# A change to a kernel

A Trainium2 kernel in raw Bass. Each change is traced through the code before it is run; then its result is given, and at the end why.

## The inputs

From the reference program:

~~~python
D_MODEL = 1024
BATCH = 1
SEQ = 512
DEPTH = 1
DEC_BATCH = 8
DEC_SEQ = 8
PAST_LEN = 4096
PAGE_SIZE = 128
MIX_WIDTH = D_MODEL
SGU_WIDTH = MIX_WIDTH // 2
CONV_WIDTH = MIX_WIDTH - SGU_WIDTH
SGU_HEADS = 4
SGU_HEAD_DIM = SGU_WIDTH // SGU_HEADS
CHUNK = 128
CONV_K = 31
MEM_TOKENS = 256
X_HEADS = 4
X_HEAD_DIM = D_MODEL // X_HEADS
FFN_DIM = 4 * D_MODEL
IN_COLS = 2 * SGU_WIDTH + 2 * CONV_WIDTH
EPS = 1e-6
kernel_name = 'hymba_sgu_conformer_macaron_decoder_step'
_drawn_inputs = setup_inputs
def setup_inputs(seed: int = 0) -> dict:
    key = jax.random.key(seed)
    ks = iter(jax.random.split(key, 48))
    def nrm(shape, scale):
        return jax.random.normal(next(ks), shape, jnp.float32) * scale
    def gain(shape):
        return 1.0 + nrm(shape, 0.02)
    L = DEPTH
    d = D_MODEL
    return {
        'x_prompt': nrm((BATCH, SEQ, d), 1.0),
        'x_sample': nrm((DEC_BATCH, DEC_SEQ, d), 1.0),
        'mem_prompt': nrm((BATCH, MEM_TOKENS, d), 1.0),
        'cache_mem_k': nrm((L, DEC_BATCH, MEM_TOKENS, X_HEADS, X_HEAD_DIM), 1.0),
        'cache_mem_v': nrm((L, DEC_BATCH, MEM_TOKENS, X_HEADS, X_HEAD_DIM), 1.0),
        'state_conv': nrm((L, DEC_BATCH, CONV_K - 1, CONV_WIDTH), 0.5),
        'ffn1_g_pre': gain((L, d)),
        'ffn1_w_gate': nrm((L, d, FFN_DIM), d ** -0.5),
        'ffn1_w_up': nrm((L, d, FFN_DIM), d ** -0.5),
        'ffn1_w_down': nrm((L, FFN_DIM, d), FFN_DIM ** -0.5),
        'ffn1_g_post': gain((L, d)),
        'mix_g_pre': gain((L, d)),
        'mix_w_in': nrm((L, d, IN_COLS), d ** -0.5),
        'sgu_ln_g': gain((L, SGU_WIDTH)),
        'sgu_ln_b': nrm((L, SGU_WIDTH), 0.02),
        'sgu_w_s': nrm((L, SGU_HEADS, CHUNK, CHUNK), CHUNK ** -0.5),
        'sgu_b_s': 1.0 + nrm((L, SGU_HEADS, CHUNK), 0.02),
        'conv_w': nrm((L, CONV_K, CONV_WIDTH), CONV_K ** -0.5),
        'conv_b': nrm((L, CONV_WIDTH), 0.02),
        'conv_ln_g': gain((L, CONV_WIDTH)),
        'conv_ln_b': nrm((L, CONV_WIDTH), 0.02),
        'mix_w_out': nrm((L, MIX_WIDTH, d), MIX_WIDTH ** -0.5),
        'mix_g_post': gain((L, d)),
        'mem_g': gain((L, d)),
        'xattn_g_pre': gain((L, d)),
        'xattn_w_q': nrm((L, d, X_HEADS * X_HEAD_DIM), d ** -0.5),
        'xattn_w_k': nrm((L, d, X_HEADS * X_HEAD_DIM), d ** -0.5),
        'xattn_w_v': nrm((L, d, X_HEADS * X_HEAD_DIM), d ** -0.5),
        'xattn_w_o': nrm((L, X_HEADS * X_HEAD_DIM, d), (X_HEADS * X_HEAD_DIM) ** -0.5),
        'xattn_g_post': gain((L, d)),
        'ffn2_g_pre': gain((L, d)),
        'ffn2_w_gate': nrm((L, d, FFN_DIM), d ** -0.5),
        'ffn2_w_up': nrm((L, d, FFN_DIM), d ** -0.5),
        'ffn2_w_down': nrm((L, FFN_DIM, d), FFN_DIM ** -0.5),
        'ffn2_g_post': gain((L, d)),
    }
def setup_inputs(seed=0):
    import zlib
    import numpy as np
    out = dict(_drawn_inputs(seed))
    spreads = {}
    factors = {'ffn1_g_pre': 3.885,
     'ffn1_g_post': 5.909,
     'sgu_ln_g': 8.091,
     'sgu_ln_b': 8.57,
     'sgu_b_s': 4.702,
     'conv_b': 4.197,
     'conv_ln_g': 7.084,
     'conv_ln_b': 8.0,
     'mix_g_post': 4.064,
     'mem_g': 2.911,
     'xattn_g_pre': 4.992,
     'xattn_g_post': 18.973,
     'ffn2_g_pre': 28.985,
     'ffn2_g_post': 47.087}
    for name, (base, spread) in spreads.items():
        noise = np.random.default_rng([zlib.crc32(name.encode()), seed]).standard_normal(out[name].shape)
        drawn = base * np.exp(spread * noise) if base else spread * noise
        out[name] = __import__('jax').numpy.asarray(drawn.astype(out[name].dtype))
    for name, factor in factors.items():
        out[name] = (out[name] * factor).astype(out[name].dtype)
    return out
~~~

## The kernel

This version passes the check below. Parts that the changes do not touch are left out, as marked.

~~~python
from contextlib import ExitStack
import concourse.bass as bass
from concourse import mybir
F32 = mybir.dt.float32
F32R = mybir.dt.float32r
ACT = mybir.ActivationFunctionType
ALU = mybir.AluOpType
AX_X = mybir.AxisListType.X
ds = bass.ds
PARTS = 2
PDT = F32R
PRODUCTS = [(0, 0), (0, 1), (1, 0)]
P = 128
D = 1024
KT = D // P
FFN = 4096
SEQ = 512
NB = 8
DEC = 8
T = SEQ + NB * DEC
HALF = T // 2
FOLD = T // 4
BLOCKS = FFN // D
# ... lines 24 to 31 left out
GLU_S = LEFT + SEQ
GLU_W = GLU_S + NB * (LEFT + DEC)
EPS = 1e-6
TT = 5
JOBS_PER_BLOCK = 3 * KT
SLABS_PER_BLOCK = JOBS_PER_BLOCK // 2
GROUPS = 8
KH = KT // 2
RAW = 2
# ... lines 41 to 46 stand in the diff
        self.jobs = 0
        self.aux = {}
        self.base = {}
    def job_run(self, name, count):
        self.base[name] = (self.jobs, self.n)
        self.jobs += count
        self.n += count
    def use(self, *names):
        for name in names:
            self.aux[name] = (len(self.aux), self.n)
            self.n += 1
def make_plan():
    pl = Plan()
    pl.use("x0", "x1", "gains", "x2", "x3", "x4", "convw", "spatial", "pre1")
    pl.job_run("ffn1", BLOCKS * JOBS_PER_BLOCK)
    pl.use("post1", "pre2")
    pl.job_run("glu0", 4)
    pl.use("state0", "state1", "mem0", "mem1")
    pl.job_run("glu1", 4)
    pl.use("rcol")
# ... lines 67 to 69 left out
    pl.use("vt0")
    pl.job_run("k2", 2)
    pl.job_run("sv2", 1)
    pl.use("vt1")
    pl.job_run("sv3", 1)
    pl.use("vt2")
    pl.job_run("u0", 1)
    pl.use("vt3")
# ... lines 78 to 82 left out
    pl.use("cmean", "glu", "sg0", "sg1", "cvar", "sg2", "sg3")
    pl.job_run("v4", 4)
    pl.job_run("out", 8)
    pl.use("vtok0", "post2", "vtok1", "ktok0", "ktok1", "pre3")
    pl.job_run("q", 8)
    for i in range(4):
        pl.use(f"sc{i}")
        for b in (2 * i, 2 * i + 1):
            pl.use(f"kta{b}", f"ktb{b}")
            if b:
                pl.use(f"ss{b - 1}")
        if i:
            pl.use(f"pt{i - 1}")
    pl.use("pt3", "ss7", "pv0", "pv1", "pv2", "sprob", *[f"pv{o}" for o in range(3, 8)], "pvs", "pvt")
# ... lines 97 to 104 stand in the diff
    pl = make_plan()
    y_prompt, y_sample, mem_k_o, mem_v_o, cs_p, cs_s, cv_p, cv_s = out
    w2 = {n: a[n].rearrange("l r c -> (l r) c") for n in (
        "ffn1_w_gate", "ffn1_w_up", "ffn1_w_down", "ffn2_w_gate", "ffn2_w_up", "ffn2_w_down", "mix_w_in",
        "mix_w_out", "xattn_w_q", "xattn_w_k", "xattn_w_v", "xattn_w_o")}
    x_p = a["x_prompt"].rearrange("b s d -> (b s) d")
    x_s = a["x_sample"].rearrange("b s d -> (b s) d")
    ck = a["cache_mem_k"].rearrange("l b m h d -> (l b) m (h d)")
    cv = a["cache_mem_v"].rearrange("l b m h d -> (l b) m (h d)")
    ctx = ExitStack()
    with ctx:
# ... lines 116 to 132 left out
        def sem(name):
            return ctx.enter_context(nc.semaphore(name))
        ident = sb("ident", [P, P])
        ones = sb("ones", [P, P])
        epst = sb("epst", [P, 3])
# ... lines 138 to 140 left out
        bd = sb("bd", [NB * DEC, 4, NB * DEC])
        bsb = sb("bsb", [P, 4, P])
        osm = sb("osm", [P, CW])
        gsm = sb("gsm", [P, CT, NB * DEC])
# ... lines 145 to 150 left out
        vrs, rc = small[:, 80:85], small[:, 85:90]
        h = sb("h", [P, KT, T])
        raw = sb("raw", [P, RAW, KT, 256])
        rr = views("region_r", [("R", [P, T], F32), ("acc", [P, T], F32)], [("part", [P, 4, HALF], F32)])
        rw = views("region_w", [("wp", [P, 2, PARTS, KT, P], PDT), ("kT", [P, KT, MEM], F32), ("vtok", [P, MT, D], F32)],
                   [("wu", [P, 7, PARTS, KH, P], PDT), ("q13", [P, 2, KH, P], F32)],
                   [("wp_", [P, 2, PARTS, KT, P], PDT), ("b12", [P, PARTS, KH, HALF], PDT)],
                   [("wpv", [P, 2, PARTS, KT, P], PDT), ("v5", [P, MT, D], F32)],
# ... lines 159 to 161 left out
        R, acc, part = (rr[k] for k in ("R", "acc", "part"))
        wp, kT, vtok, wu, q13, b12, memT, v5 = (rw[k] for k in ("wp", "kT", "vtok", "wu", "q13", "b12", "memT", "v5"))
        above = PARTS * KT * T
        ra = views("region_a", [("nb", [P, 7, PARTS, KH, HALF], PDT)], [("n", [P, PARTS, KT, T], PDT)],
                   [("pT", [P, 8, SEQ], F32), ("kts", [P, 2, KT, MEM], F32)],
                   [("pT_", [P, 8, SEQ], F32), ("vx", [P, 2, MT, D], F32)],
# ... lines 168 to 170 left out
                   [("a0", [P, above], F32), ("xin", [P, TT, D], F32)],
                   [("a1", [P, above], F32), ("sv", [P, TT, SGW], F32), ("glu", [P, CT, GLU_W], F32)],
                   [("a2", [P, above], F32), ("memraw", [P, MT, D], F32)],
                   [("a3", [P, above], F32), ("kring", [P, 3, MT, D], F32)],
                   [("a4", [P, above], F32), ("ytok", [P, TT, D], F32)])
        rm = views("region_mid", [("mid", [P, PARTS, KT, T], PDT)], [("ktok", [P, MT, D], F32)],
                   [("prob", [P, 2, HEADS, MEM], F32), ("k3", [P, MT, D], F32), ("qs", [P, KT, 2, 4 * 40], F32)],
                   [("taps0", [P, NB, DEC, TAPS], F32), ("spare0", [P, 4 * T - TAPS * NB * DEC], F32),
                    ("lng", [P, SGW], F32), ("lnb", [P, SGW], F32), ("straw", [120, 2, CW], F32),
                    ("taps1", [P, NB, DEC, TAPS], F32), ("spare1", [P, 8 * T - 2 * SGW - 2 * CW - TAPS * NB * DEC], F32)])
# ... lines 181 to 183 left out
        rt = views("region_t", [("sq", [P, 2, T], F32), ("sil", [P, 2, T], F32)],
# ... lines 185 to 191 left out
        xin, memraw, sv, glu, kring, ytok = (ra[k] for k in ("xin", "memraw", "sv", "glu", "kring", "ytok"))
        sq, sil, psm, os_ = (rt[k] for k in ("sq", "sil", "psm", "os"))
# ... lines 194 to 198 left out
        memjunk = sil[:, :, :].rearrange("p a b -> p (a b)")[:, 0:D]
        gate_c, up_c = sq, sil
        def square_of(t):
            return (sq, sil)[t // 2 % 2][:, t % 2]
# ... lines 203 to 207 left out
        ROOTS = {"plain": (1.0, 0), "half": (4.0, 1), "query": (float(D // HEADS), 2)}
        GAINS = ["ffn1_g_pre", "ffn1_g_post", "mix_g_pre", "mix_g_post", "mem_g", "xattn_g_pre",
                 "xattn_g_post", "ffn2_g_pre", "ffn2_g_post"]
        gain = {name: [gvec[:, 8 * i + t:8 * i + t + 1] for t in range(KT)] for i, name in enumerate(GAINS)}
# ... lines 212 to 222 left out
        def weights(J):
            if down_index(J) == THIRD:
                return third_down
            for name, place in NORMED.items():
                i = J - pl.base[name][0]
                if i in (1, 4):
                    return place
# ... lines 230 to 242 left out
        slot_free = [sem(f"slot_free{i}") for i in range(4)]
        job_done = sem("job_done")
        filled = sem("filled")
        loaded = [sem(f"loaded{i}") for i in range(RAW)]
        whi, wlo = sem("whi"), sem("wlo")
        ld_small, ld_cw, ld_ws, ld_bs, ld_ln, ld_st = (sem(f"ld_{x}") for x in ("small", "cw", "ws", "bs", "ln", "st"))
        ld_rest = sem("ld_rest")
        ld_mem, ld_xs, ld_bd = sem("ld_mem"), sem("ld_xs"), sem("ld_bd")
        ld_x = [sem(f"ld_x{i}") for i in range(4)]
        ld_k = [sem(f"ld_k{i}") for i in range(4)]
        ld_v = [sem(f"ld_v{i}") for i in range(6)]
        id_set, const_set, masked, bd_zero, glu_zero, eps_set = (
            sem(x) for x in ("id_set", "const_set", "masked", "bd_zero", "glu_zero", "eps_set"))
        mem_sq, mem_rt, mem_rs, mem_n = (sem(x) for x in ("mem_sq", "mem_rt", "mem_rs", "mem_n"))
        gate_out, gate_scaled, k_stored, v_stored = (sem(x) for x in ("gate_out", "gate_scaled", "k_stored", "v_stored"))
        normed, turned_b, b_hi, b_lo = sem("normed"), sem("turned_b"), sem("b_hi"), sem("b_lo")
        a11_hi, q13_hi, q2_hi, a2_hi, q4_hi = (sem(x) for x in ("a11_hi", "q13_hi", "q2_hi", "a2_hi", "q4_hi"))
        a11_lo, q13_lo, q2_lo, a2_lo, q4_lo = (sem(x) for x in ("a11_lo", "q13_lo", "q2_lo", "a2_lo", "q4_lo"))
        q1_hi, q1_lo = sem("q1_hi"), sem("q1_lo")
        q13_sum, q2_sum, q4_sum = (sem(x) for x in ("q13_sum", "q2_sum", "q4_sum"))
        p1_done, p5_done, p6_done, p2_done, p7_done, p4_done = (sem(f"p{i}_done") for i in (1, 5, 6, 2, 7, 4))
        p1_copied, p6_copied, p7_copied, c22_done = (sem(x) for x in ("p1_copied", "p6_copied", "p7_copied", "c22_done"))
        c21_silu, c11_silu, c22_silu = (sem(x) for x in ("c21_silu", "c11_silu", "c22_silu"))
        c21_mul, c11_mul, c22_mul = (sem(x) for x in ("c21_mul", "c11_mul", "c22_mul"))
        gated, mid_hi, mid_ready = sem("gated"), sem("mid_hi"), sem("mid_ready")
        sums = {}
        for s, parts in (("pre", ("squared", "recip", "summed", "hi", "ready")),
                         ("post", ("squared", "recip", "added", "scaled", "done"))):
            made = {x: sem(f"{s}_{x}") for x in parts}
            for i in range(1, 5):
                sums[f"{s}{i}"] = made
        sums["cmean"] = {"summed": sem("cmean_summed")}
        sums["cvar"] = {x: sem(f"cvar_{x}") for x in ("squared", "recip", "summed")}
        NORMS = ("pre1", "post1", "pre2", "cvar", "post2", "pre3", "post3", "pre4", "post4")
        rooted, spread = sem("rooted"), sem("spread")
# ... lines 278 to 281 left out
            each = KT - 2 if x == "added" else PER_NORM[x]
            return sums[s][x], (int(s[-1]) - 1) * each + count
        sv_st, sv_mv, sv_rt, sv_rs, sv_n, sv_b = (sem(x) for x in ("sv_st", "sv_mv", "sv_rt", "sv_rs", "sv_n", "sv_b"))
        conv_step, cc_ready, cn_ready, act_b = (sem(x) for x in ("conv_step", "cc_ready", "cn_ready", "act_b"))
        taps_scaled, taps_added = sem("taps_scaled"), sem("taps_added")
        sc_half = sem("sc_half")
        mx_ready, rs_ready, p_ready = sem("mx_ready"), sem("rs_ready"), sem("p_ready")
        smx_ready, srs_ready, sp_ready = sem("smx_ready"), sem("srs_ready"), sem("sp_ready")
        qs_zero, qs_ready, ps_zero, s_exp, os_ready = (
# ... lines 291 to 303 stand in the diff
            return s[:, :, :].rearrange("p a b -> p (a b)")
        def eight(s):
            return flat(s).rearrange("p (t c) -> p t c", c=P)
        def sample_out(part, g):
            return mid[:, part, :, SEQ + 32 * g:SEQ + 32 * (g + 1)].rearrange("p (h d) t -> p d h t", d=2)
        def turned_out(g):
            return aux("pvt")[:, 0, 2 * g * P:2 * (g + 1) * P].rearrange("p (d h t) -> p d h t", d=2, h=HEADS)
        def halves(ap):
            return ap.rearrange("p (a b) -> p a b", a=2)
        def spread_of(name, half):
            return aux(name)[:, 1, 0:HALF] if half else aux(name)[:, 0, FOLD:FOLD + HALF]
        def spread_over(name):
            return flat(aux(name))[:, FOLD:FOLD + 2 * (512 - FOLD)].rearrange("p (a b) -> p a b", a=2)[:, :, 0:HALF]
        def wait_aux(eng, name):
            eng.wait_ge(filled, pl.aux[name][0] + 1)
# ... lines 319 to 327 left out
        def free_aux(ins, name):
            free(ins, pl.aux[name][1])
# ... lines 330 to 368 left out
        def sample_window(ct, k):
            return glu[:, ct, GLU_S:GLU_W].rearrange("p (b k) -> p b k", b=NB)[:, :, k:k + DEC]
# ... lines 371 to 384 left out
        def _(sp):
            def load_slab(s, src, b=0):
                if s >= RAW:
                    before = 2 * (s - RAW)
                    if is_kv(before):
                        sp.wait_ge(job_done, before + 2)
                    else:
                        sp.wait_ge(wlo, prepared(before) + 2 + b * KT)
                sp.dma_start(raw[:, s % RAW], src).then_inc(loaded[s % RAW], 16)
            def load_after_group(s, src, name, g, b):
                sp.wait_ge(q4_lo, group_count(name, g, b))
                sp.dma_start(raw[:, s % RAW], src).then_inc(loaded[s % RAW], 16)
# ... lines 397 to 400 left out
            def load_ffn(name):
# ... lines 402 to 404 left out
                def gate_up(b, g):
                    w = up if g % 2 else gate
                    return w[:, :, ds(b * D + 256 * (g // 2), 256)]
# ... lines 408 to 419 left out
                with sp.Fori(1, BLOCKS) as b:
                    for g in range(RAW):
                        sp.wait_ge(wlo, prepared(2 * (s0 + 10 + g)) + 2 - KT + b * KT)
                        sp.dma_start(raw[:, (s0 + g) % RAW], gate_up(b, g)).then_inc(loaded[(s0 + g) % RAW], 16)
# ... lines 424 to 426 left out
                if name == "ffn1":
                    sp.wait_ge(job_done, pl.base[name][0] + BLOCKS * JOBS_PER_BLOCK - KT + 1)
                    sp.dma_start(memraw[:, :, :], a["mem_prompt"].rearrange("b (t p) d -> p (b t) d", p=P))\
                        .then_inc(ld_mem, 16)
            for i in range(4):
                sp.dma_start(xin[:, i], x_p[i * P:(i + 1) * P, :]).then_inc(ld_x[i], 16)
            sp.dma_start(xin[0:NB * DEC, 4], x_s).then_inc(ld_xs, 16)
            sp.dma_start(wsr[:, :, :], a["sgu_w_s"].rearrange("l h i j -> i (l h) j")).then_inc(ld_ws, 16)
            sp.wait_ge(ld_small, 16 * 6)
            load_ffn("ffn1")
            load_static("glu0", 25)
            sp.wait_ge(wlo, prepared(2 * (o_slab - 1)) + 2)
            sp.dma_start(values[6], cv[6].rearrange("(t p) d -> p t d", p=P)).then_inc(values_in[6][0], 16)
            sp.wait_ge(wlo, prepared(2 * o_slab) + 2)
            sp.dma_start(values[7], cv[7].rearrange("(t p) d -> p t d", p=P)).then_inc(values_in[7][0], 16)
            sp.wait_ge(vs_used, 7)
            sp.dma_start(raw[:, (o_slab + 1) % RAW], static_slab(o_slab + 1)).then_inc(loaded[(o_slab + 1) % RAW], 16)
            wait_aux(sp, "pvs")
            sp.dma_start(raw[:, (o_slab + 2) % RAW], static_slab(o_slab + 2)).then_inc(loaded[(o_slab + 2) % RAW], 16)
            load_slab(o_slab + 3, static_slab(o_slab + 3))
            load_ffn("ffn2")
            for i in range(4):
# ... lines 449 to 456 stand in the diff
        @block.gpsimd
        def _(pool):
            nc.gpsimd.memset(epst[:, 1:2], 4.0 * EPS).then_inc(eps_set, 1)
            nc.gpsimd.memset(epst[:, 2:3], EPS * (D // HEADS)).then_inc(eps_set, 1)
            nc.gpsimd.memset(epst[:, 0:1], EPS).then_inc(eps_set, 1)
            nc.gpsimd.memset(ident[:, :], 0.0).then_inc(id_set, 1)
            nc.gpsimd.memset(ones[:, :], 1.0).then_inc(const_set, 1)
            pool.wait_ge(id_set, 1)
# ... lines 465 to 476 left out
            for b in range(NB):
                o = slice(b * DEC, (b + 1) * DEC)
                pool.dma_start(bd[o, :, o], wsT[0:DEC, :, 0:DEC]).then_inc(ld_bd, 16)
            def ffn(name):
                def add_weights(g, b):
# ... lines 482 to 484 left out
                    nc.gpsimd.tensor_tensor(a11_of(s), a11_of(s), q13[:, 0], ALU.add).then_inc(q2_sum, 1)
                    pool.wait_ge(q2_lo, group_count(name, g, b))
                    nc.gpsimd.tensor_tensor(a11_of(s), a12_of(s), a11_of(s), ALU.add).then_inc(q4_sum, 1)
# ... lines 488 to 499 left out
            pool.dma_start(cs_s[0, :, 0:LEFT - DEC, :], a["state_conv"][0, :, DEC:LEFT, :]).then_inc(stored, 16)
            pool.wait_ge(sv_b, TT)
            pool.dma_start(cv_p[0, 0, :, :], sv[:, 3]).then_inc(stored, 16)
            pool.dma_start(cv_s.rearrange("l b s c -> (l b s) c"), sv[0:NB * DEC, 4]).then_inc(stored, 16)
# ... lines 504 to 509 left out
            pool.dma_start(cs_s[0, :, LEFT - DEC:LEFT, :], osm[0:NB * DEC, :]).then_inc(stored, 16)
# ... lines 511 to 536 left out
        def _(act):
            def prepare(J, b=0, products=None):
# ... lines 539 to 546 left out
                elif last_user(J) is not None:
# ... lines 548 to 564 left out
            def root(name, n_features, kind="plain", beside=None):
                k, col = ROOTS[kind]
                wait_aux(act, name)
                nc.scalar.activation(folded[:, :], aux(name)[:, 0, 0:FOLD], ACT.Sqrt, scale=k / n_features,
                                     bias=epst[:, col:col + 1]).then_inc(rooted, 1)
# ... lines 570 to 585 left out
            def pre_norm(post, pre, g, job, kind="plain", dst=n, ahead=None, behind_first=None):
                for t in range(KT):
# ... lines 588 to 591 left out
                    nc.scalar.activation(dst[:, 0, t], h[:, t], ACT.Copy, scale=gain[g][t]).then_inc(sums[pre]["hi"], 1)
# ... lines 593 to 601 left out
            def gates(name, i, func, ahead=False):
                J, u = pl.base[name][0] + i, pl.base[name][1] + i
                for e in range(2):
# ... lines 605 to 607 left out
                    nc.scalar.activation(sil[:, e], sil[:, e], func).then_inc(gate_out, 1)
            def ffn(name, post, beside=None):
# ... lines 610 to 677 left out
                def silu_rest(g, b):
# ... lines 679 to 681 left out
                    nc.scalar.activation(gate_c[:, 1, t2], gate_c[:, 1, t2], ACT.Silu, scale=-1.0).then_inc(c22_silu, 1)
# ... lines 683 to 769 left out
                for i in range(KT):
# ... lines 771 to 774 left out
                    if name == "ffn2" and i < KT - 1:
                        nc.scalar.activation(f[:, i], f[:, i], ACT.Copy, scale=gain["ffn2_g_post"][i]).then_inc(y_gained, 1)
# ... lines 777 to 806 left out
            def memory_roots():
# ... lines 808 to 813 left out
                nc.scalar.activation(mss, mss, ACT.Sqrt, scale=1.0 / D, bias=epst[:, 0:1]).then_inc(mem_rt, 1)
# ... lines 815 to 827 left out
            for t in range(MT):
                wait_aux(act, f"mem{t}")
                for kt in range(KT):
                    ins = nc.scalar.activation(memT[:, kt, t * P:(t + 1) * P], eight(aux(f"mem{t}"))[:, kt, :], ACT.Copy,
                                               scale=gain["mem_g"][kt])
# ... lines 833 to 886 left out
            act.wait_ge(sv_mv, TT)
            nc.scalar.activation(vrs[:, 0:4], bag[:, 1:8:2], ACT.Sqrt, bias=epst[:, 0:1])
            nc.scalar.activation(vrs[0:64, 4:5], bag[0:64, 9:10], ACT.Sqrt, bias=epst[0:64, 0:1]).then_inc(sv_rt, 1)
# ... lines 890 to 896 left out
            for t in range(CT):
# ... lines 898 to 903 left out
                nc.scalar.activation(sq[:, t % 2], f[:, 4 + t], ACT.Square).then_inc(sums["cvar"]["squared"], 1)
            for t in range(4):
# ... lines 906 to 908 left out
                nc.scalar.activation(mid[:, 0, t], sil[:, t % 2], ACT.Copy).then_inc(mid_hi, 1)
            root_spread("cvar")
            for t in range(CT):
                act.wait_ge(cn_ready, t + 1)
                nc.scalar.activation(f[:, 4 + t], f[:, 4 + t], ACT.Silu, scale=clg[t], bias=clb[t]).then_inc(act_b, 1)
# ... lines 914 to 920 left out
            def rows_turned(name, rows):
                for t in range(MT):
                    wait_aux(act, f"{name}{t}")
                    free_aux(nc.scalar.activation(rows[:, t], flat(aux(f"{name}{t}")), ACT.Copy), f"{name}{t}")
            def project(job, post, beside=None):
                behind = pl.base[job][0] + KT
                for t in range(KT):
# ... lines 928 to 932 left out
                    if t == 0:
                        warm(ACT.Sqrt)
# ... lines 935 to 943 left out
                root(post, D, beside=before_spread)
# ... lines 945 to 948 left out
            for t in range(KT):
# ... lines 950 to 952 left out
                nc.scalar.activation(qs[:, t].rearrange("p g (b c) -> p g b c", b=4)[:, :, :, 0:DEC],
                                     f[:, t, SEQ:T].rearrange("p (g b k) -> p g b k", g=2, b=4), ACT.Copy).then_inc(qs_ready, 1)
            def keys_turned(b):
                wait_aux(act, f"kta{b}")
                free_aux(nc.scalar.activation(kts[:, b % 2, :, 0:P], eight(aux(f"kta{b}")), ACT.Copy), f"kta{b}")
            def probs_turned(i):
                wait_aux(act, f"pt{i}")
                free_aux(nc.scalar.activation(pT[:, :, i * P:(i + 1) * P], eight(aux(f"pt{i}")), ACT.Copy), f"pt{i}")
            act.wait_ge(k_stored, 16)
            for i in range(4):
                if i >= 2:
                    wait_aux(act, f"pt{i - 2}")
                for hd in range(HEADS):
                    if hd % 2 == 0:
                        act.wait_ge(mx_ready, 2 * i + hd // 2 + 1)
                    ins = nc.scalar.activation(prob[:, i % 2, hd], aux(f"sc{i}")[:, hd // 2, (hd % 2) * MEM:(hd % 2 + 1) * MEM],
                                               ACT.Exp, bias=mx[:, 4 * i + hd:4 * i + hd + 1],
                                               accum_out=sm[:, 4 * i + hd:4 * i + hd + 1])
                free_aux(ins, f"sc{i}")
# ... lines 972 to 978 left out
            def out_high(o):
                wait_aux(act, f"pv{o}")
                ins = nc.scalar.activation(mid[:, 0, o, 0:SEQ], aux(f"pv{o}")[:, 0, :], ACT.Copy)
                ins.then_inc(mid_hi, 1)
            for r in range(2):
                act.wait_ge(smx_ready, r + 1)
                nc.scalar.activation(psm[:, r], psm[:, r], ACT.Exp, bias=smx[:, r:r + 1],
# ... lines 986 to 990 left out
            for t in range(MT):
                for g in range(2):
                    ins = nc.scalar.activation(ps[:, t, g].rearrange("p h (b c) -> p h b c", b=4)[:, :, :, 0:DEC],
                                               aux("sprob")[:, t, g * P:(g + 1) * P].rearrange("p (h b c) -> p h b c", h=HEADS, b=4),
                                               ACT.Copy)
            free_aux(ins, "sprob")
            for o in range(3, 8):
                out_high(o)
            wait_aux(act, "pvs")
            nc.scalar.activation(os_[:, 0], aux("pvs")[:, 0, 0:MEM], ACT.Copy).then_inc(os_ready, 1)
            wait_aux(act, "pvt")
            for g in range(2):
                ins = nc.scalar.activation(sample_out(0, g), turned_out(g), ACT.Copy)
            ins.then_inc(mid_hi, 1)
            project("o", "post3")
# ... lines 1006 to 1019 stand in the diff
            def prepare(J, b=0):
                if isinstance(b, int):
                    J, b = J + JOBS_PER_BLOCK * b, 0
                if is_kv(J) or J >= pl.jobs:
                    return
                s = J // 2
                dve.wait_ge(whi, prepared(J) + 1 + b * KT)
                V.tensor_tensor(weights(J)[:, 1], raw[:, s % RAW, :, (J % 2) * P:(J % 2 + 1) * P],
                                weights(J)[:, 0].bitcast(F32), ALU.subtract).then_inc(wlo, 1)
            def add_square(name, t):
# ... lines 1030 to 1034 left out
                V.tensor_tensor(acc[:, :], sq[:, 0] if t == 1 else acc[:, :], sq[:, t % 2], ALU.add)\
                    .then_inc(sums[name]["added"], 1)
            def reciprocal(name):
                dve.wait_ge(rooted, NORMS.index(name) + 1)
                V.reciprocal(folded[:, :], folded[:, :]).then_inc(sums[name]["recip"], 1)
            def low_part(pre, g, t, dst=n):
                dve.wait_ge(*normed_to(pre, "hi", t + 1))
                V.scalar_tensor_tensor(out=dst[:, 1, t], in0=h[:, t], scalar=gain[g][t], in1=dst[:, 0, t].bitcast(F32),
                                       op0=ALU.mult, op1=ALU.subtract).then_inc(sums[pre]["ready"], 1)
            def post_norm(post, g, pre=None, gpre=None, dst=n, behind=None):
                reciprocal(post)
# ... lines 1046 to 1048 left out
                def scaled(t):
                    dst, by = (f[:, t], R[:, :]) if t else (halves(f[:, t]), spread_over(post))
                    V.scalar_tensor_tensor(out=dst, in0=dst, scalar=gain[g][t], in1=by,
                                           op0=ALU.mult, op1=ALU.mult).then_inc(sums[post]["scaled"], 1)
                def added(t):
                    dve.wait_ge(*normed_to(post, "scaled", t + 1))
                    V.tensor_tensor(h[:, t], h[:, t], f[:, t], ALU.add).then_inc(sums[post]["done"], 1)
                def low(t):
# ... lines 1057 to 1062 left out
                low(0)
                scaled(2)
                added(1)
                for t in range(3, KT):
                    scaled(t)
                    added(t - 1)
                    low(t - 2)
                added(KT - 1)
                low(KT - 2)
                low(KT - 1)
            def pre_sum(pre, job):
                reciprocal(pre)
# ... lines 1075 to 1079 left out
            def take_scaled(dst, J, u):
                dve.wait_ge(job_done, J + 1)
                free(V.tensor_tensor(halves(dst), slot(u)[:, :, 0:HALF], halves(R[:, :]), ALU.mult), u)
            def scale_gate(name, e):
                dve.wait_ge(gate_out, GATE0[name] + e + 1)
                V.tensor_tensor(sil[:, e], sil[:, e], R[:, :], ALU.mult).then_inc(gate_scaled, 1)
            def ffn(name, post, g_pre, beside=None):
# ... lines 1087 to 1090 left out
                def low(tile, src):
                    dve.wait_ge(mid_hi, HI0[name] + tile + 1)
                    V.tensor_tensor(mid[:, 1, tile], src, mid[:, 0, tile].bitcast(F32), ALU.subtract).then_inc(mid_ready, 1)
                def multiply(i, e):
                    dve.wait_ge(job_done, J0 + i + 1)
                    free(V.tensor_tensor(halves(sil[:, e]), slot(u0 + i)[:, :, 0:HALF], halves(sil[:, e]), ALU.mult), u0 + i)
                def first_pair():
# ... lines 1098 to 1101 left out
                    V.scalar_tensor_tensor(out=halves(f[:, 0]), in0=halves(h[:, 0]), scalar=gain[g_pre][0], in1=spread_over(pre),
                                           op0=ALU.mult, op1=ALU.mult).then_inc(normed, 1)
                    wait_freed(dve, pre)
                    for t in range(1, KT):
                        V.scalar_tensor_tensor(out=f[:, t], in0=h[:, t], scalar=gain[g_pre][t], in1=R[:, :],
                                               op0=ALU.mult, op1=ALU.mult).then_inc(normed, 1)
                    take_scaled(sil[:, 0], J0, u0)
                    take_scaled(sil[:, 1], J0 + 1, u0 + 1)
# ... lines 1110 to 1147 left out
                def sum_q13(g, b):
# ... lines 1149 to 1152 left out
                    V.tensor_tensor(q13[:, :, :, :], a22_and_a11(s), a21_twice(s), ALU.add).then_inc(q13_sum, 1)
# ... lines 1154 to 1190 left out
                def multiply_c21(g, b):
                    dve.wait_ge(c21_silu, pair_count(name, g, b))
                    dve.wait_ge(p4_done, group_count(name, g, b))
                    V.scalar_tensor_tensor(out=up_c[:, 1, t1], in0=slot(group_use(name, g))[:, 0, 0:HALF], scalar=-1.0,
                                           in1=gate_c[:, 1, t1], op0=ALU.mult, op1=ALU.mult).then_inc(c21_mul, 1)
                def multiply_first(g, b):
# ... lines 1197 to 1199 left out
                    V.tensor_tensor(up_c[:, 0], up_c[:, 0], gate_c[:, 0], ALU.mult).then_inc(c11_mul, 1)
                def multiply_c22(g, b):
# ... lines 1202 to 1204 left out
                    V.scalar_tensor_tensor(out=up_c[:, 1, t2], in0=up_c[:, 1, t2], scalar=-1.0, in1=gate_c[:, 1, t2],
                                           op0=ALU.mult, op1=ALU.mult).then_inc(c22_mul, 1)
# ... lines 1207 to 1325 left out
            def memory_rows():
                dve.wait_ge(mem_rt, 1)
                V.reciprocal(mss, mss).then_inc(mem_rs, 1)
                dve.wait_ge(mem_rs, 1)
                for t in range(MT):
                    V.tensor_scalar(memraw[:, t], memraw[:, t], mss[:, t:t + 1], None, ALU.mult).then_inc(mem_n, 1)
# ... lines 1332 to 1355 left out
            def conv(pair, beside):
                for e in range(2):
                    wait_use_freed(dve, pl.base[f"glu{pair}"][1] + 2 + e)
                for k in range(TAPS):
# ... lines 1360 to 1362 left out
                    for e in range(2):
# ... lines 1364 to 1366 left out
                        if k == 0:
                            V.tensor_scalar(dst, src, w, convb[ct], ALU.mult, ALU.add).then_inc(conv_step, 1)
# ... lines 1369 to 1407 left out
            def spatial_scale():
                dve.wait_ge(sv_rt, 1)
                V.reciprocal(vrs[:, 0:4], vrs[:, 0:4])
                V.reciprocal(vrs[0:64, 4:5], vrs[0:64, 4:5]).then_inc(sv_rs, 1)
                dve.wait_ge(ld_ln, 32)
                for i in range(TT):
                    m = token_tile(i)[1]
                    V.scalar_tensor_tensor(out=sv[0:m, i], in0=sv[0:m, i], scalar=bag[0:m, 2 * i:2 * i + 1], in1=lng[0:m, :],
                                           op0=ALU.subtract, op1=ALU.mult).then_inc(sv_n, 1)
                dve.wait_ge(sv_rs, 1)
                for i in range(TT):
                    m = token_tile(i)[1]
                    dve.wait_ge(sv_n, i + 1)
                    V.scalar_tensor_tensor(out=sv[0:m, i], in0=sv[0:m, i], scalar=vrs[0:m, i:i + 1], in1=lnb[0:m, :],
                                           op0=ALU.mult, op1=ALU.add).then_inc(sv_b, 1)
# ... lines 1423 to 1428 left out
            for t in range(CT):
                ins = V.scalar_tensor_tensor(out=halves(f[:, 4 + t]), in0=aux("cmean")[:, :, 0:HALF], scalar=-1.0 / CW,
# ... lines 1431 to 1433 left out
                else:
                    free_aux(ins, "cmean")
            def gated_low(t):
                dve.wait_ge(mid_hi, HI0["mix"] + t + 1)
                V.tensor_tensor(mid[:, 1, t], sil[:, t % 2], mid[:, 0, t].bitcast(F32), ALU.subtract).then_inc(mid_ready, 1)
            dve.wait_ge(ld_bs, 16)
            for t in range(4):
# ... lines 1441 to 1443 left out
                s = sil[:, t % 2]
                V.tensor_tensor(s[:, 0:SEQ].rearrange("p (c i) -> p c i", c=4), aux(f"sg{t}")[:, 0, :].rearrange("p (c i) -> p c i", c=4),
                                bsb[:, t:t + 1, :].to_broadcast([P, 4, P]), ALU.add)
                free_aux(V.tensor_tensor(s[:, SEQ:T].rearrange("p (b i) -> p b i", b=NB),
                                         aux(f"sg{t}")[:, 1, 0:NB * DEC].rearrange("p (b i) -> p b i", b=NB),
                                         bsb[:, t:t + 1, 0:DEC].to_broadcast([P, NB, DEC]), ALU.add), f"sg{t}")
                wait_freed(dve, f"sg{t}")
                V.tensor_tensor(s, s, f[:, t], ALU.mult).then_inc(gated, 1)
                if t:
                    gated_low(t - 1)
                if t == 2:
                    reciprocal("cvar")
            gated_low(3)
            wait_freed(dve, "cvar")
            for t in range(CT):
                V.tensor_tensor(f[:, 4 + t], f[:, 4 + t], R[:, :], ALU.mult).then_inc(cn_ready, 1)
# ... lines 1460 to 1480 left out
            def keys_turned(b):
                wait_aux(dve, f"ktb{b}")
                free_aux(V.tensor_copy(kts[:, b % 2, :, P:2 * P], eight(aux(f"ktb{b}"))), f"ktb{b}")
            def sample_scores(b):
                wait_aux(dve, f"ss{b}")
                got, sums_of = aux(f"ss{b}")[:, 0, 0:MEM], psm[:, b // 4]
                if b % 4 == 0:
                    free_aux(V.tensor_copy(sums_of, got), f"ss{b}")
                else:
                    wait_freed(dve, f"ss{b - 1}")
                    free_aux(V.tensor_tensor(sums_of, got, sums_of, ALU.add), f"ss{b}")
            def scale_rows(i):
                c = slice(4 * i, 4 * i + 4)
                wait_freed(dve, f"sc{i}")
                V.reciprocal(sm[:, c], sm[:, c]).then_inc(rs_ready, 1)
                dve.wait_ge(rs_ready, i + 1)
                for hd in range(HEADS):
                    V.tensor_scalar(prob[:, i % 2, hd], prob[:, i % 2, hd], sm[:, 4 * i + hd:4 * i + hd + 1], None, ALU.mult)\
                        .then_inc(p_ready, 1)
            for i in range(4):
                for half in range(2):
                    if half == 0:
# ... lines 1503 to 1505 left out
                    V.tensor_reduce(mx[:, 4 * i + 2 * half:4 * i + 2 * half + 2],
                                    aux(f"sc{i}")[:, half, :].rearrange("p (h m) -> p h m", h=2),
# ... lines 1508 to 1521 left out
            for r in range(2):
                dve.wait_ge(s_exp, r + 1)
                V.reciprocal(ssm[:, r:r + 1], ssm[:, r:r + 1]).then_inc(srs_ready, 1)
                dve.wait_ge(srs_ready, r + 1)
                V.tensor_scalar(psm[:, r], psm[:, r], ssm[:, r:r + 1], None, ALU.mult).then_inc(sp_ready, 1)
            for o in range(KT):
                dve.wait_ge(mid_hi, HI0["att"] + o + 1)
                free_aux(V.tensor_tensor(mid[:, 1, o, 0:SEQ], aux(f"pv{o}")[:, 0, :], mid[:, 0, o, 0:SEQ].bitcast(F32),
                                         ALU.subtract), f"pv{o}")
            wait_aux(dve, "pvs")
            free_aux(V.tensor_copy(os_[:, 1], aux("pvs")[:, 1, 0:MEM]), "pvs")
            dve.wait_ge(mid_hi, HI0["att"] + KT + 1)
            for g in range(2):
                ins = V.tensor_tensor(sample_out(1, g), turned_out(g), sample_out(0, g).bitcast(F32), ALU.subtract)
            free_aux(ins, "pvt")
            project("o", "post3")
            post_norm("post3", "xattn_g_post", "pre4", "ffn2_g_pre", mid, "ffn2")
            pre_sum("pre4", "ffn2")
            ffn("ffn2", "post4", "ffn2_g_pre")
# ... lines 1541 to 1556 stand in the diff
                for k, (wi, xi) in enumerate(PRODUCTS):
                    for half in range(2):
                        ins = pe.matmul(slot(u)[:, half, 0:HALF], weights(J)[:, wi, kt], X(xi, kt, half),
                                        start=kt == 0 and k == 0, stop=kt == KT - 1 and k == len(PRODUCTS) - 1)
                if kt == KT - 1:
                    ins.then_inc(job_done, 1)
            def start_job(name, i, b=0):
                J, u = pl.base[name][0] + i, pl.base[name][1] + i
                wait_slot(pe, u, 6 * b)
                pe.wait_ge(wlo, prepared(J) + 1 + b * KT)
                return J, u
            def job(name, i, X, need=None, b=0):
                J, u = start_job(name, i, b)
                for kt in range(KT):
                    if need:
                        need(kt)
                    job_products(J, u, X, kt)
            def memory_jobs(name, count, between=None):
                for i in range(count):
# ... lines 1576 to 1579 left out
                    for kt in range(KT):
                        ins = pe.matmul(slot(u)[:, 0, 0:MEM], raw[:, s % RAW, kt, (J % 2) * P:(J % 2 + 1) * P], memT[:, kt, :],
                                        start=kt == 0, stop=kt == KT - 1)
                        if between and i == 0 and kt == 4:
                            between()
                    ins.then_inc(job_done, 1)
            def half_of(tile):
                return lambda part, kt, half: tile[:, part, kt, half * HALF:(half + 1) * HALF]
# ... lines 1588 to 1590 left out
            def turn(name, tiles):
                wait_slot(pe, pl.aux[name][1])
                for dst, src in tiles:
                    m = src.shape[0]
                    ins = pe.transpose(dst, src, ident[0:m, 0:m])
                ins.then_inc(filled, 1)
            def fold_in(name, src, start, stop):
                for j in range(4):
                    ins = pe.matmul(aux(name)[j * 32:(j + 1) * 32, 0, 0:FOLD], ones[:, 0:32], src[:, j * FOLD:(j + 1) * FOLD],
# ... lines 1600 to 1607 left out
            def sum_tile(name, t, count, src):
                if t == 0:
                    wait_slot(pe, pl.aux[name][1])
                if name == "cmean":
                    for half in range(2):
                        ins = pe.matmul(aux(name)[:, half, 0:HALF], ones[:, :], src[:, half * HALF:(half + 1) * HALF],
# ... lines 1614 to 1620 left out
            def sum_squares(name, first=None, second=None):
                wait_slot(pe, pl.aux[name][1])
                pe.wait_ge(*normed_to(name, "added", KT - 2))
                fold_in(name, acc, True, False)
# ... lines 1625 to 1627 left out
                fold_in(name, sq[:, (KT - 1) % 2], False, True).then_inc(filled, 1)
# ... lines 1629 to 1661 left out
            def ffn(name, pre):
# ... lines 1663 to 1717 left out
                def block_of(g0, b):
                    def down_part(J, u, tiles):
                        for kt in tiles:
                            pe.wait_ge(mid_ready, MID0[name] + kt + 1 + b * KT)
# ... lines 1722 to 1749 left out
                def operand_ready(kt):
                    if kt in (0, KH):
                        pe.wait_ge(b_lo, 8 * STAGE[name] + (4 if kt else 2))
# ... lines 1753 to 1809 left out
            def spatial(heads):
                pe.wait_ge(sv_b, TT)
                pe.wait_ge(masked, 1)
                pe.wait_ge(ld_bd, 16 * NB)
# ... lines 1814 to 1831 left out
            for t in range(CT):
                pe.wait_ge(*normed_to("cvar", "squared", t + 1))
                sum_tile("cvar", t, CT, sq[:, t % 2])
            spatial((2, 3))
            memory_jobs("v4", 4, lambda: spread_out("cvar"))
            def turn_row(name, src, t):
                turn(f"{name}{t}", [(eight(aux(f"{name}{t}"))[:, ft, :], src[:, ft, t * P:(t + 1) * P]) for ft in range(KT)])
            jobs("out", half_of(mid), lambda kt: pe.wait_ge(mid_ready, MID0["mix"] + kt + 1))
# ... lines 1840 to 1862 left out
            def turn_probs(i):
                pe.wait_ge(p_ready, 4 * i + 4)
                turn(f"pt{i}", [(eight(aux(f"pt{i}"))[:, 2 * hd + t, :], prob[:, i % 2, hd, t * P:(t + 1) * P])
                                for hd in range(HEADS) for t in range(MT)])
            for i in range(4):
# ... lines 1868 to 1878 left out
                for b in (2 * i, 2 * i + 1):
                    pe.wait_ge(ld_k[b % 4], 16 * (b // 4 + 1))
                    keys = kring[:, b % 4] if b % 4 < 3 else k3[:, :, :]
                    for t, x in enumerate("ab"):
                        turn(f"kt{x}{b}", [(eight(aux(f"kt{x}{b}"))[:, ft, :], keys[:, t, ft * P:(ft + 1) * P]) for ft in range(KT)])
# ... lines 1884 to 1900 left out
            turn("sprob", [(aux("sprob")[:, t, r * P:(r + 1) * P], psm[:, r, t * P:(t + 1) * P]) for r in range(2) for t in range(MT)])
# ... lines 1902 to 1905 left out
            for b in range(NB):
# ... lines 1907 to 1913 left out
                ins.then_inc(vs_used if b < NB - 1 else filled, 1)
            def turn_samples():
                pe.wait_ge(os_ready, 1)
                wait_freed(pe, "pvs")
                turn("pvt", [(aux("pvt")[:, 0, (2 * g + d) * P:(2 * g + d + 1) * P], os_[:, g, d * P:(d + 1) * P])
                             for g in range(2) for d in range(2)])
            def half_job(J, u, half):
                for kt in range(KT):
                    if half == 0:
                        wait_freed(pe, f"pv{kt}")
                    for k, (wi, xi) in enumerate(PRODUCTS):
                        ins = pe.matmul(slot(u)[:, half, 0:HALF], weights(J)[:, wi, kt], mid[:, xi, kt, half * HALF:(half + 1) * HALF],
                                        start=kt == 0 and k == 0, stop=kt == KT - 1 and k == len(PRODUCTS) - 1)
# ... lines 1927 to 1930 left out
            second = start_job("o", 1)
            half_job(*second, 0)
            wait_freed(pe, "pvt")
            half_job(*first, 1).then_inc(job_done, 1)
            half_job(*second, 1).then_inc(job_done, 1)
            for i in range(2, KT):
                job("o", i, half_of(mid))
            sum_squares("post3")
# ... lines 1939 to 1965 stand in the diff
        "ffn1_g_pre", "ffn1_w_gate", "ffn1_w_up", "ffn1_w_down", "ffn1_g_post",
        "mix_g_pre", "mix_w_in", "sgu_ln_g", "sgu_ln_b", "sgu_w_s", "sgu_b_s",
        "conv_w", "conv_b", "conv_ln_g", "conv_ln_b", "mix_w_out", "mix_g_post",
        "mem_g", "xattn_g_pre", "xattn_w_q", "xattn_w_k", "xattn_w_v", "xattn_w_o", "xattn_g_post",
        "ffn2_g_pre", "ffn2_w_gate", "ffn2_w_up", "ffn2_w_down", "ffn2_g_post"]
_OUTS = [(1, 512, 1024), (8, 8, 1024), (1, 1, 256, 4, 256), (1, 1, 256, 4, 256), (1, 1, 30, 512), (1, 8, 30, 512),
         (1, 1, 128, 512), (1, 8, 8, 512)]
def kernel(**inputs):
# ... lines 1974 to 1988 left out
~~~

## The check

Each version is built for the chip and then run in the instruction-level simulator with its race detector on. The run must end, and the outputs must be finite and agree with the reference within bounds. A version can fail by a data race, a semaphore race, a deadlock, NaN or inf, wrong values, a read of memory that it has not written, or a refusal by the build. The simulator fills memory that was never written with NaN and refuses most reads of bytes that still belong to an earlier tile.

## Change 1, to the kernel above

~~~diff
--- before.py
+++ after.py
@@ -41,6 +41,8 @@
 P1, P5, P6, P2, P7, P4, P3 = range(7)
 def token_tile(i):
     return i * P, (P if i < 4 else NB * DEC)
+def row_width(i):
+    return D if i < 4 else D // 2
 class Plan:
     def __init__(self):
         self.n = 0
@@ -97,8 +99,8 @@
     pl.job_run("o", 8)
     pl.use("post3", "pre4")
     pl.job_run("ffn2", BLOCKS * JOBS_PER_BLOCK)
-    pl.use("yh0", "post4", "yf0")
-    for i in range(1, TT):
+    pl.use("yh0", "yh1", "post4", "yf0", "yf1")
+    for i in range(2, TT):
         pl.use(f"yh{i}", f"yf{i}")
     return pl
 def build(nc, a, out):
@@ -291,13 +293,15 @@
             sem(x) for x in ("qs_zero", "qs_ready", "ps_zero", "s_exp", "os_ready"))
         vs_used, gs_ready = sem("vs_used"), sem("gs_ready")
         stored, y_stored = sem("stored"), sem("y_stored")
-        y_gained, y_recip = sem("y_gained"), sem("y_recip")
+        y_gained, y_recip, y_paired = sem("y_gained"), sem("y_recip"), sem("y_paired")
         def slot(u):
             return slots[u % 4]
         o_slab = pl.base["o"][0] // 2
         values = [kring[:, 0], kring[:, 1], kring[:, 2], vx[:, 0], vx[:, 1], v5[:, :, :]] + [
             raw[:, s % RAW].rearrange("p k c -> p (k c)").rearrange("p (t d) -> p t d", t=MT) for s in (o_slab + 1, o_slab)]
         values_in = [(ld_v[i], 16) for i in range(6)] + [(ld_x[i], 32) for i in range(2)]
+        f_pairs, h_pairs = (place.rearrange("p (k a t) -> p k a t", k=KT // 2, a=2)
+                            for place in (sil[:, 1, 0:D // 2], ytok[:, 4, D // 2:D]))
         def aux(name):
             return slot(pl.aux[name][1])
         def flat(s):
@@ -449,8 +453,10 @@
                 wait_freed(sp, f"yf{i}")
                 sp.dma_start(y_prompt[0, i * P:(i + 1) * P, :], ytok[:, i]).then_inc(y_stored, 16)
             wait_freed(sp, "yf4")
-            sp.dma_start(y_sample.rearrange("b s d -> (b s) d"), ytok[0:NB * DEC, 4]).then_inc(y_stored, 16)
-            sp.wait_ge(y_stored, 16 * TT)
+            for half in range(2):
+                sp.dma_start(y_sample.rearrange("b s d -> (b s) d")[:, half * D // 2:(half + 1) * D // 2],
+                             ytok[half * NB * DEC:(half + 1) * NB * DEC, 4, 0:D // 2]).then_inc(y_stored, 16)
+            sp.wait_ge(y_stored, 16 * (TT + 1))
             sp.wait_ge(stored, 16 * 5)
             sp.wait_ge(k_stored, 16)
             sp.wait_ge(v_stored, 16)
@@ -1006,14 +1012,17 @@
             pre_norm("post3", "pre4", "ffn2_g_pre", "ffn2", dst=mid)
             ffn("ffn2", "post4")
             k, col = ROOTS["half"]
+            def copy_rows(i):
+                w = row_width(i)
+                wait_aux(act, f"yh{i}")
+                free_aux(nc.scalar.activation(ytok[:, i, 0:w], flat(aux(f"yh{i}"))[:, 0:w], ACT.Copy), f"yh{i}")
+            copy_rows(0)
+            copy_rows(1)
             wait_aux(act, "post4")
-            nc.scalar.activation(vrs[:, 0:4], aux("post4")[:, 0, 0:4], ACT.Sqrt, scale=k / D, bias=epst[:, col:col + 1])
-            free_aux(nc.scalar.activation(vrs[0:64, 4:5], aux("post4")[0:64, 0, 4:5], ACT.Sqrt, scale=k / D,
-                                          bias=epst[0:64, col:col + 1]), "post4")
-            for i in range(TT):
-                m = token_tile(i)[1]
-                wait_aux(act, f"yh{i}")
-                free_aux(nc.scalar.activation(ytok[0:m, i], flat(aux(f"yh{i}"))[0:m, :], ACT.Copy), f"yh{i}")
+            free_aux(nc.scalar.activation(vrs[:, :], aux("post4")[:, 0, 0:TT], ACT.Sqrt, scale=k / D,
+                                          bias=epst[:, col:col + 1]), "post4")
+            for i in range(2, TT):
+                copy_rows(i)
         @block.vector
         def _(dve):
             V = nc.vector
@@ -1541,16 +1550,22 @@
             last = pl.base["ffn2"][1] + BLOCKS * JOBS_PER_BLOCK - 1
             wait_use_freed(dve, last)
             V.tensor_scalar(sil[:, 0], f[:, KT - 1], gain["ffn2_g_post"][KT - 1], None, ALU.mult).then_inc(y_gained, 1)
+            dve.wait_ge(y_gained, KT - 1)
+            V.tensor_copy(f_pairs[:, :, 0], f[:, 0:KT // 2, SEQ:])
+            V.tensor_copy(f_pairs[:, 0:KT // 2 - 1, 1], f[:, KT // 2:KT - 1, SEQ:])
+            V.tensor_scalar(f_pairs[:, KT // 2 - 1, 1], f[:, KT - 1, SEQ:], gain["ffn2_g_post"][KT - 1], None,
+                            ALU.mult).then_inc(y_paired, 1)
+            V.tensor_copy(h_pairs[:, :, 0], h[:, 0:KT // 2, SEQ:])
+            V.tensor_copy(h_pairs[:, :, 1], h[:, KT // 2:KT, SEQ:]).then_inc(y_paired, 1)
             wait_freed(dve, "post4")
-            V.reciprocal(rc[:, 0:4], vrs[:, 0:4])
-            V.reciprocal(rc[0:64, 4:5], vrs[0:64, 4:5]).then_inc(y_recip, 1)
+            V.reciprocal(rc[:, :], vrs[:, :]).then_inc(y_recip, 1)
             dve.wait_ge(y_recip, 1)
             for i in range(TT):
-                m = token_tile(i)[1]
+                w = row_width(i)
                 wait_aux(dve, f"yf{i}")
                 wait_freed(dve, f"yh{i}")
-                free_aux(V.scalar_tensor_tensor(out=ytok[0:m, i], in0=flat(aux(f"yf{i}"))[0:m, :], scalar=rc[0:m, i:i + 1],
-                                                in1=ytok[0:m, i], op0=ALU.mult, op1=ALU.add), f"yf{i}")
+                free_aux(V.scalar_tensor_tensor(out=ytok[:, i, 0:w], in0=flat(aux(f"yf{i}"))[:, 0:w], scalar=rc[:, i:i + 1],
+                                                in1=ytok[:, i, 0:w], op0=ALU.mult, op1=ALU.add), f"yf{i}")
         @block.tensor
         def _(pe):
             def job_products(J, u, X, kt):
@@ -1939,27 +1954,40 @@
             ffn("ffn2", "pre4")
             def rows_of_h(i):
                 o, m = token_tile(i)
-                turn(f"yh{i}", [(flat(aux(f"yh{i}"))[0:m, kt * P:(kt + 1) * P], h[:, kt, o:o + m]) for kt in range(KT)])
+                if i < 4:
+                    turn(f"yh{i}", [(flat(aux(f"yh{i}"))[:, kt * P:(kt + 1) * P], h[:, kt, o:o + m]) for kt in range(KT)])
+                else:
+                    pe.wait_ge(y_paired, 2)
+                    turn(f"yh{i}", [(flat(aux(f"yh{i}"))[:, kt * P:(kt + 1) * P], h_pairs[:, kt].rearrange("p a t -> p (a t)"))
+                                    for kt in range(KT // 2)])
             def rows_of_f(i):
                 o, m = token_tile(i)
                 if i == 0:
                     pe.wait_ge(y_gained, KT)
-                turn(f"yf{i}", [(flat(aux(f"yf{i}"))[0:m, kt * P:(kt + 1) * P], (f[:, kt] if kt < KT - 1 else sil[:, 0])[:, o:o + m])
-                                for kt in range(KT)])
+                if i < 4:
+                    turn(f"yf{i}", [(flat(aux(f"yf{i}"))[:, kt * P:(kt + 1) * P], (f[:, kt] if kt < KT - 1 else sil[:, 0])[:, o:o + m])
+                                    for kt in range(KT)])
+                else:
+                    pe.wait_ge(y_paired, 1)
+                    turn(f"yf{i}", [(flat(aux(f"yf{i}"))[:, kt * P:(kt + 1) * P], f_pairs[:, kt].rearrange("p a t -> p (a t)"))
+                                    for kt in range(KT // 2)])
             def sum_rows():
                 for i in range(TT):
                     o, m = token_tile(i)
-                    for src in (acc, sq[:, (KT - 1) % 2]):
-                        ins = pe.matmul(aux("post4")[0:m, 0, i:i + 1], src[:, o:o + m], ones[:, 0:1],
-                                        start=src is acc, stop=src is not acc)
+                    for low in range(0, P, m):
+                        for src in (acc, sq[:, (KT - 1) % 2]):
+                            ins = pe.matmul(aux("post4")[low:low + m, 0, i:i + 1], src[:, o:o + m], ones[:, 0:1],
+                                            start=src is acc, stop=src is not acc)
                 return ins
             rows_of_h(0)
+            rows_of_h(1)
             wait_slot(pe, pl.aux["post4"][1])
             pe.wait_ge(*normed_to("post4", "added", KT - 2))
             pe.wait_ge(*normed_to("post4", "squared", KT))
             sum_rows().then_inc(filled, 1)
             rows_of_f(0)
-            for i in range(1, TT):
+            rows_of_f(1)
+            for i in range(2, TT):
                 rows_of_h(i)
                 rows_of_f(i)
 _INS = ["x_prompt", "x_sample", "mem_prompt", "cache_mem_k", "cache_mem_v", "state_conv",
~~~

### Trace

1. Hunks in order.
 - `row_width(i)`: 1024 for rows 0 to 3, 512 for row 4.
 - Plan tail: `yh0, yh1, post4, yf0, yf1`, then pairs from 2. This changes PSUM slots and `filled` counts.
 - New semaphore `y_paired`; views `f_pairs` in `sil[:, 1, 0:512]` and `h_pairs` in `ytok[:, 4, 512:1024]`.
 - SP: the sample output leaves in two DMAs, and the `y_stored` target becomes 96.
 - ACT: `copy_rows(0)` and `copy_rows(1)` move before the `post4` root; one Sqrt covers 128 partitions by 5 columns.
 - DVE: a wait on `y_gained`, five packing instructions, one reciprocal, width `w` in the final sums.
 - PE: row 4 is turned from the packed views; `sum_rows` writes column 4 on both partition halves; issue order changes.

2. Plan against PE order. With U the first use after ffn2, the uses are yh0 U, yh1 U+1, post4 U+2, yf0 U+3, yf1 U+4, yh2 U+5, yf2 U+6, yh3 U+7, yf3 U+8, yh4 U+9, yf4 U+10. PE issues `rows_of_h(0)`, `rows_of_h(1)`, `sum_rows().then_inc(filled, 1)`, `rows_of_f(0)`, `rows_of_f(1)`, then h and f alternately from 2. The orders agree, so each `wait_aux` count names its own fill.

3. Can the slots deadlock? Slot is use mod 4.
 - yf1 needs yh0 freed: ACT `copy_rows(0)`, which needs only yh0 filled.
 - yh2 needs yh1 freed: ACT `copy_rows(1)`.
 - yf2 needs post4 freed: the ACT Sqrt, behind those two copies.
 - yh3 needs yf0 freed: DVE trip 0, which needs post4 freed and yh0 freed, both earlier.
 - yf3 needs yf1 freed: DVE trip 1. yh4 needs yh2 freed: ACT. yf4 needs yf2 freed: DVE trip 2.

 ACT waits for yh0, yh1, post4, yh2 in that order and PE fills them in that order. PE's `pe.wait_ge(y_gained, KT)` stands before yf0; the DVE increment that completes it depends only on the last ffn2 slot. No cycle appears.

4. The new `dve.wait_ge(y_gained, KT - 1)`. ACT gives seven increments (`i < KT - 1`), and DVE gives one immediately before the wait. Could the value 7 be six from ACT plus one from DVE, leaving `f[:, 6]` without its gain while `f_pairs[:, 0:KT // 2 - 1, 1]` copies `f[:, 4:7]`? Counting alone allows it. The order has to come from `wait_use_freed(dve, last)`, which precedes the DVE increment. The DVE instruction after it reads `f[:, KT - 1]`, so the freeing instruction is the one that evacuates tile 7. In ACT's loop `for i in range(KT)`, the gain of tile 6 ends trip 6 and the evacuation would stand in trip 7. The Trainium skill gives ScalarE a strict FIFO queue and says an attached update fires on completion. The evacuation itself is in lines left out. If it is ACT's, as the ACT gain in the same loop suggests, all seven increments precede the DVE one, and the wait has one possible meaning.

5. `f_pairs` and the earlier life of `sil[:, 1]`. The view takes 512 of 576 floats. In ffn2 the half is `up_c[:, 1]`, feeding the mid tiles. Readers there (the ACT high copies, the DVE low parts) precede the down jobs that consume mid; the last down job precedes the freed slot. The final squares used here are in `sq[:, (KT - 1) % 2]`, that is `sq[:, 1]`, another buffer. The scaled tile 7 is `sil[:, 0]`. Nothing printed touches `sil[:, 1]` again.

6. `h_pairs` and region_a. `a4` takes `above` = 2·8·576 = 9216 floats, so `ytok[:, 4, 512:]` starts at 9216 + 4·1024 + 512 = 13824. One `nb` entry is 2·4·288 = 2304 floats, so 13824 is the start of `nb[:, 6]`. Does PE still read it? Those are gate and up products of the last block, issued before its last down job; matmuls complete in program order by the Trainium skill, and the DVE copy sits behind `wait_use_freed(dve, last)`. The chain PE, job completion, freed slot, DVE orders the overwrite. ACT's later row 4 copy writes only 0:512, so it does not touch the packed h.

7. Are all packed bytes written? f: a=0 gets tiles 0 to 3, a=1 gets tiles 4 to 6 plus tile 7 through `tensor_scalar` with its gain. h: `h[:, 0:4, SEQ:]` and `h[:, 4:8, SEQ:]`, shapes [128, 4, 64] on both sides. `y_paired` is incremented after the f group and again after the h group, by DVE alone. The copies without an increment precede them in the same FIFO. PE waits for 2 before yh4 and 1 before yf4.

8. Mapping. Source `h_pairs[:, kt]` flattens to 128 columns a·64+t; its transpose puts token t, feature kt·128+c at partition t, and feature 512+kt·128+c at partition 64+t. Four destinations fill columns 0:512, one bank. The DMAs take partitions 0:64 to output columns 0:512 and 64:128 to 512:1024. Both follow `wait_freed(sp, "yf4")`. Six DMAs give 96, the number awaited.

9. `sum_rows`. For i below 4, `range(0, 128, 128)` gives one pass. For i = 4, `low` is 0 and 64, each with start on `acc` and accumulation on `sq`. Output partitions 64:128 are column tile 64, a start position the skill lists. A start clears bits over the bank times the written quadrants; earlier columns are already complete and keep data, and the pair at 64 follows its own start directly. So the Sqrt over `[:, 0, 0:TT]` reads written values on all 128 partitions.

10. Scaling row 4. `rc[:, 4:5]` holds the same token statistic in both halves, matching step 8. `rc[:, :]` is incremented through `y_recip`, and DVE waits for it before use as a scalar. Per trip, the `yf` operand is the only PSUM tensor input; `ytok` and `rc` are SBUF, all starting at partition 0.

11. Early copies. `copy_rows(0)` and `(1)` write ytok rows over old nb entries after yh0 and yh1 are filled, and those transposes follow every ffn2 matmul on PE. Listed semaphores number under the 256 on the core, of which some are reserved.

12. Weighing. No fault is established. The riskiest new access is the copy of `f[:, 6]` under a mixed count of 7; `wait_use_freed(dve, last)` is the line that closes it, subject to the unprinted evacuation lines. Should that order not hold, a semaphore race would be met first. The forecast is a pass.

Verdict before the run: it passes the check (chance of passing: 80 in 100).

### Result

The version failed with a semaphore race.

~~~text
SemaphoreRace: DVE (I-5601) waits for semaphore $230 y_gained >= 7, which can be met by Activation (I-2835) (incremented it to 7) and also by DVE (I-5599) (incremented it to 8): on hardware the wait may pass after either.
~~~

## Trying a fix

DVE I-5601 waits for `y_gained` >= 7, the line `dve.wait_ge(y_gained, KT - 1)` that the change added. The semaphore gets eight increments: seven from ACT's gains (`i < KT - 1`), the seventh being I-2835, and one from DVE's `V.tensor_scalar(sil[:, 0], ...)`, I-5599, which brought it to 8 in this run. That increment comes from an instruction issued before the wait, so it is not ordered after it. The message shows that `wait_use_freed(dve, last)`, on which step 4 leant, does not order it after ACT's seventh either. Six ACT gains plus DVE's could thus pass the wait with `f[:, 6]` ungained. The wait must count all eight, as PE's `pe.wait_ge(y_gained, KT)` does. The `y_paired` waits mix no engines.

~~~diff
--- before.py
+++ after.py
@@ -1551,5 +1551,5 @@
             wait_use_freed(dve, last)
             V.tensor_scalar(sil[:, 0], f[:, KT - 1], gain["ffn2_g_post"][KT - 1], None, ALU.mult).then_inc(y_gained, 1)
-            dve.wait_ge(y_gained, KT - 1)
+            dve.wait_ge(y_gained, KT)
             V.tensor_copy(f_pairs[:, :, 0], f[:, 0:KT // 2, SEQ:])
             V.tensor_copy(f_pairs[:, 0:KT // 2 - 1, 1], f[:, KT // 2:KT - 1, SEQ:])
~~~

With eight increments in all and a wait for eight, none is left uncounted, and all ACT gains precede the packing copies. The DVE increment belongs to an instruction ahead of the wait and ACT's seven were reached in the failing run, so no deadlock should arise. The residual risk is a fault that the race report hid, in the reuse of `sil[:, 1]` and `ytok[:, 4, D // 2:D]` or in the sums at partitions 64 to 127; their orders look sound. Chance of passing: 88 in 100.

The patched version passed the check.

The run confirms that a wait for all eight increments passes the check; it was not run on a chip. The patch is a cure. It also makes the packing wait for DVE's own write of `sil[:, 0]`, which the packing does not read. It does not show that `f[:, 6]` was ever read ungained. No other printed place needs mending.

## Why change 1 failed

The rule that decides is this: an increment that a wait for at least a count did not count is safe when it is ordered after the wait, or after the increments that the wait counted. It races when it is ordered after neither and the wait can also be met by it in place of a counted one.

Before the change the printed waiter on `y_gained` was PE, at `KT`, which is the full total. No increment was left uncounted, so none needed such an order.

Whether a chip would be harmed is not settled. The lines that free the last slot are not printed, and no chip was run. Without an order behind ACT's last gain, a copy of `f[:, 6]` before its gain is possible.

The trace in hindsight. Step 4 asked the right question, "six from ACT plus one from DVE". It then closed it with "the wait has one possible meaning", by way of `wait_use_freed(dve, last)` and a guess that ACT frees the last slot. That was inferred from the loop's shape, and step 12 ranked a pass above it.

The printed code was enough to show the risk of a semaphore race, though not to decide it. The waiter's own increment stands before its wait, two engines raise one semaphore, and the threshold is one below their total of 8. Only an order behind ACT's seventh increment could have made that safe, and it rested on unprinted lines.

The slot, address and DMA counts of steps 3, 6 and 8 hold on a recount.

To carry over. When a wait for at least a count stands below a semaphore's total, find each increment that it does not count, and check that it is ordered after the wait or after the increments that the wait counts. With neither order it races if the wait can also be met by it in place of a counted one. An increment that the waiting engine gives before its wait, as here, cannot be safe by the first.
